# A change to a kernel

A Trainium2 kernel in raw Bass. Each change is traced through the code before it is run; then its result is given, and at the end why.

## The inputs

From the reference program:

~~~python
D_MODEL = 1024
BATCH = 1
SEQ = 1024
DEPTH = 1
GRID_W = 64
EPS = 1e-6
D_MIX = D_MODEL
NA_HEAD_DIM = 64
NA_WIDTH = D_MIX // 2
NA_HEADS = NA_WIDTH // NA_HEAD_DIM
NA_KH = 8
NA_KW = 16
DN_HEAD_DIM = 128
DN_WIDTH = D_MIX - NA_WIDTH
DN_HEADS = DN_WIDTH // DN_HEAD_DIM
DN_CONV = 5
DN_CHUNK = 64
IN_SIZES = (NA_WIDTH,) * 4 + (DN_WIDTH,) * 4 + (DN_HEADS,) * 4
D_IN = sum(IN_SIZES)
MIX_WIDTH = D_MODEL
FNET_WIDTH = MIX_WIDTH // 2
FNET_GROUPS = 4
FNET_GROUP_DIM = FNET_WIDTH // FNET_GROUPS
HEAD_DIM = 64
N_Q_HEADS = (MIX_WIDTH - FNET_WIDTH) // HEAD_DIM
N_KV_HEADS = 2
GQA_GROUP = N_Q_HEADS // N_KV_HEADS
ATTN_WIDTH = N_Q_HEADS * HEAD_DIM
KV_WIDTH = N_KV_HEADS * HEAD_DIM
IN_WIDTH = FNET_WIDTH + ATTN_WIDTH + 2 * KV_WIDTH
D_FF = 2752
AXIS_DIM = HEAD_DIM // 2
ROPE_THETA = 10000.0
Q_BLOCK = 128
_drawn_inputs = setup_inputs
def setup_inputs(seed=0):
    out = dict(first_inputs(seed))
    for name, value in second_inputs(seed + 1).items():
        if name != "x":
            out[name + "_2"] = value
    return out
def setup_inputs(seed=0):
    import zlib
    import numpy as np
    out = dict(_drawn_inputs(seed))
    spreads = {}
    factors = {'norm_w': 4.018,
     'qk_gain_q': 8.0,
     'qk_gain_k': 8.0,
     'rpb': 24.357,
     'dn_norm_w': 6.159,
     'ffn1_norm_2': 2.84,
     'mix_norm_2': 2.731,
     'fnet_b_2': 40.096,
     'q_norm_2': 8.0,
     'k_norm_2': 8.0,
     'ffn2_norm_2': 10.456}
    for name, (base, spread) in spreads.items():
        noise = np.random.default_rng([zlib.crc32(name.encode()), seed]).standard_normal(out[name].shape)
        drawn = base * np.exp(spread * noise) if base else spread * noise
        out[name] = __import__('jax').numpy.asarray(drawn.astype(out[name].dtype))
    for name, factor in factors.items():
        out[name] = (out[name] * factor).astype(out[name].dtype)
    return out
~~~

## The kernel

This version passes the check below. Parts that the changes do not touch are left out, as marked.

~~~python
import itertools
import numpy as np
from contextlib import ExitStack
L = 1024
D = 1024
KC = D // 128
FF = 2752
FT = 22
UNITS = 10
GATE_UP = 3 + 4 * UNITS
DOWN_PRODUCTS = (("P1", "A11", "B11", None), ("P6", "S2", "T2", None), ("P2", "A12", "B21", (0, 1)), ("P7", "S3", "T3", None),
                 ("P5", "S1", "T1", None), ("c22", None, None, (1, 0)), ("P3", "S4", "B22", (0, 0)), ("P4", "A22", "T4", (1, 1)))
# ... lines 13 to 19 left out
FIRST = {p[0]: min(i for i in range(NI) if ITEMS[i][0] == p[0]) for p in DOWN_PRODUCTS}
LAST = {p[0]: max(i for i in range(NI) if ITEMS[i][0] == p[0]) for p in DOWN_PRODUCTS}
PLACES = NI // 2
EXTRA = 3 * UNITS + PLACES
GOES_ON = {"P2": "P1", "P7": "P6", "P3": "P5"}
SUMS_IN = {"P1": "a1", "P2": "a1", "P6": "b1", "P7": "b1", "P5": "a2", "P3": "a2", "c22": "b2", "P4": "b3"}
RIGHT_KINDS = ("B11", "T2", "B21", "T3", "T1", "B22", "T4")
EPS = 1e-6
N_INPROJ = 32
NEG = -1.0e30
IN_ORDER = []
for _c, _rows in enumerate([(12, 8, 24, 16, 0, 4, 20, 28), (24, 16, 0, 4, 8, 20, 12, 28), (24, 16, 0, 4, 8, 20, 12, 28),
                            (24, 16, 0, 4, 20, 28, 8, 12)]):
    IN_ORDER += [_r + _c for _r in _rows]
def const_columns():
# ... lines 35 to 43 stand in the diff
class Sig:
    def __init__(self, sem, step=1):
        self.sem, self.step, self.n, self.value, self.counting = sem, step, [0], {}, True
    def up(self, key):
        self.n[0] += self.step
        if self.counting:
            assert key not in self.value, key
            self.value[key] = self.n[0]
        return self.sem, self.step
# ... lines 53 to 63 left out
    def wait_ge(self, sig, key):
        if self.e is None:
            return
        v = sig.value[key]
        if v > self.seen.get(id(sig.n), 0):
            self.e.wait_ge(sig.sem, v)
            self.seen[id(sig.n)] = v
class Idle:
# ... lines 72 to 74 left out
    tensor_copy = tensor_reduce = tensor_tensor_reduce = reciprocal = memset = dma_start = drain = idle
    preload_act_table_set = then_inc = idle
class Ring:
    def __init__(self, bufs):
        self.bufs, self.at = bufs, {}
# ... lines 80 to 82 left out
    def take(self, key, until):
        i = self.i
        self.i = (i + 1) % len(self.bufs)
        before, self.until[i], self.at[key] = self.until[i], until, i
        return self.bufs[i], before
    def share(self, key, of, until):
        i = self.at[of]
        before, self.until[i], self.at[key] = self.until[i], until, i
# ... lines 91 to 93 left out
def build(nc, A):
    import concourse.bass as bass
    from concourse import mybir
    F = mybir.dt.float32
# ... lines 98 to 101 left out
    MUL, ADD, SUB, MAX = ALU.mult, ALU.add, ALU.subtract, ALU.max
    cols, ncst = const_columns()
# ... lines 104 to 123 left out
    def sb(stack, shape, dt=F, side=None):
        made[0] += 1
        return stack.enter_context(nc.sbuf_tensor(f"t{made[0]}", shape, dt, side=side))
    scr = lambda n, shape: nc.dram_tensor(n, shape, F, kind="Internal").ap()
# ... lines 128 to 131 left out
    grow_d, beta_d = scr("grow_d", (8, L)), scr("beta_d", (8, L))
    x_d, g_d = scr("x_d", (KC, 128, L)), scr("g_d", (7 * UNITS + 4, 128, 512))
    rb_d, wb_d = scr("rb_d", (2, 128, L)), scr("wb_d", (2, 128, L))
    ps = top.enter_context(nc.psum_tensor("ps", [128, 8, 512], F))
    slot = lambda s: ps[:, 2 * s:2 * s + 2, :].rearrange("p a n -> p (a n)")
# ... lines 137 to 151 left out
    cst = sb(top, [128, ncst])
    C = lambda n, i=0, w=1: cst[:, cols[n][0] + i:cols[n][0] + i + w]
    nh = sb(top, [128, 46])
    NH = lambda n, i=0: nh[:, cols[n][0] + i:cols[n][0] + i + 1]
    IDENT = C("ident", 0, 128)
# ... lines 157 to 163 stand in the diff
        return [sb(st, [128, 1024]) for _ in range(NR)], [(sb(st, [128, 1024], R), sb(st, [128, 1024], R))
                                                         for _ in range(NS)]
# ... lines 166 to 173 stand in the diff
    I_ = Tiles()
    with ExitStack() as st:
        I_.raw, I_.sp = weight_buffers(st)
# ... lines 177 to 183 stand in the diff
            I_.t1, I_.g4 = sb(s2, [128, L]), sb(s2, [128, L])
        I_.sql, I_.sqh = sb(st, [128, L], R), sb(st, [128, L], R)
    def attention_buffers(st, T, pair_keys):
        T.P = [[sb(st, [128, L]) for _ in range(2)] for _ in range(2)]
# ... lines 188 to 190 left out
        T.diag, T.scale = sb(st, [128, 2, 4, 128]), sb(st, [128, 512])
# ... lines 192 to 223 left out
        sb(st, [128, 4, 128], side="right")
# ... lines 225 to 233 left out
    B_.raw, B_.sp = weight_buffers(bb)
# ... lines 235 to 246 left out
        F1.S, F1.t = sb(st, [128, 4, L]), sb(st, [128, 3, 512])
# ... lines 248 to 261 left out
    B_.gq = sb(bb, [128, 4, L])
# ... lines 263 to 268 left out
        Q_.scale = sb(st, [128, 512])
# ... lines 270 to 290 left out
    halves = [slice(0, 512), slice(512, 1024)]
    tok = [slice(128 * t, 128 * t + 128) for t in range(8)]
    table = [None]
    def act(e, out, in_, fn, scale=1.0, bias=None):
        if fn in (ACT.Exp, ACT.Ln) and table[0] != "lnexp":
            table[0] = "lnexp"
            e.preload_act_table_set("natural_log_exp_and_others")
        elif fn == ACT.Silu:
            table[0] = "silu"
        if bias is None:
            return e.activation(out, in_, fn, scale=scale)
        return e.activation(out, in_, fn, scale=scale, bias=bias)
    def ts(e, out, a, s1, s2, op0, op1=None):
        if op1 is None:
            return e.tensor_scalar(out, a, s1, None, op0)
        return e.tensor_scalar(out, a, s1, s2, op0, op1)
# ... lines 307 to 313 left out
        for s, key in also:
# ... lines 315 to 340 left out
    def place_free(w, q, half=1):
# ... lines 342 to 349 left out
        if q >= 0:
            w.wait_ge(w_used, q - EXTRA * sum(q >= P.item_place + PLACES for P in (FFN1, FFN2)))
# ... lines 352 to 383 left out
    store_ev, store_tk, row_store = dma("ev", 4), dma("tk"), dma("row", 2)
# ... lines 385 to 389 left out
    for n, row in enumerate(IN_ORDER):
        kind[n] = ("norm" if row < 8 else "v" if row < 12 else "silu" if row < 16
                   else "dq" if row < 20 else "dk" if row < 24 else "dv" if row < 28 else "silu")
    kind_of = lambda n: kind.get(n, "")
    normed = lambda n: kind_of(n) in ("norm", "dq", "dk")
    conved = lambda n: kind_of(n) in ("dq", "dk", "dv")
    steps_in = range(N_INPROJ + 4)
    p_sum, p_turn, p_gate = kinds("p_pe", 3)
    p_lo, p_acc, p_edge, p_y, p_conv, p_var, p_var2, p_norm0, p_norm, p_gd, w0_lo, p_gn = kinds("p_dve", 12)
    p_hi, p_sq, p_silu, p_square, p_sqh, p_ln, p_rs, p_rs2, p_tk, p_ga, w0_hi, p_ones, p_g4 = kinds("p_act", 13)
    p_wgs, p_sql = kinds("p_pool", 2)
# ... lines 401 to 411 stand in the diff
            m.then_inc(*p_sum.up("x"))
        def gate_products():
            w.wait_ge(p_wgs, 0)
            for h in halves:
                for k in range(KC):
                    r = slice(32 * (k % 4), 32 * (k % 4) + 32)
                    m = e.matmul(slot(2)[r, h], I_.wgs[:, k, :], X[:, k, h], start=k < 4, stop=k >= 4)
            m.then_inc(*p_gate.up("parts"))
        def gate_sums():
            buf, before = aside.take("sel", [(p_gd, "a"), (p_ga, "eb")])
# ... lines 422 to 455 stand in the diff
                w.wait_ge(s, key)
            for t in tok:
# ... lines 458 to 464 stand in the diff
            w.wait_ge(p_sql, n)
            ones = I_.bones if kind_of(n) == "norm" else I_.ones
            for h in halves:
                e.matmul(buf[:, h], ones[:], I_.sqh[:, h], start=True, stop=False)
                m = e.matmul(buf[:, h], ones[:], I_.sql[:, h], start=False, stop=True)
            m.then_inc(*p_sum.up(n))
        for n in steps_in:
# ... lines 472 to 477 stand in the diff
                    hi, lo = weights_of(0)
                    for k in range(KC):
                        w.wait_ge(w0_lo, k // 4)
                        w.wait_ge(p_lo, (k, 0))
                        mm3(e, slot(0)[:, halves[0]], (hi[:, tok[k]], lo[:, tok[k]]),
                            (I_.H[:, k, halves[0]], I_.Lo[:, k, halves[0]]), k == 0, k == KC - 1)
                    pe_half(e, w, 1, slot(1)[:, halves[0]], 0, I_.H, I_.Lo, lambda k: [(p_lo, (k, 0))])
                    for k in range(KC):
                        w.wait_ge(p_lo, (k, 1))
                        m = mm3(e, slot(0)[:, halves[1]], (hi[:, tok[k]], lo[:, tok[k]]),
                                (I_.H[:, k, halves[1]], I_.Lo[:, k, halves[1]]), k == 0, k == KC - 1)
                    m.then_inc(*w_used.up(0))
# ... lines 490 to 510 stand in the diff
                turn(n - 2)
            if kind_of(n - 2) == "dv":
                w.wait_ge(p_silu, n - 2)
                turn(n - 2)
            if kind_of(n - 3) == "dk":
                w.wait_ge(p_norm, n - 3)
                turn(n - 3)
    def dve_inproj(e, w):
# ... lines 519 to 531 left out
        for k in range(1, KC):
            w.wait_ge(p_sq, k)
            if k > 1:
                w.wait_ge(p_acc, k - 1)
            e.tensor_tensor(I_.t2[:], I_.t2[:], square_at(k)[:], ADD).then_inc(*p_acc.up(k))
        for b in I_.ev:
            e.memset(b[:, 0:2], 0.0)
# ... lines 539 to 577 stand in the diff
            for d in range(2):
                m = e.tensor_copy(G[:, :, 4 * d:4 * d + 4],
                                  pg[:, 0, 32 * d:32 * d + 32].rearrange("p (t h) -> p t h", t=8))
            m.then_inc(*p_gd.up("G"))
            w.wait_ge(p_gd, "G")
            total = pg[:, 1, 0:64].rearrange("p (t h) -> p t h", t=8)
# ... lines 584 to 599 stand in the diff
                    old = m - 4
                    if kind_of(old) in ("v", "dv", "dk"):
                        w.wait_ge(p_turn, old)
                    if kind_of(old) in ("silu", "norm", "dq", "dk"):
                        w.wait_ge(store_ev[m % 4], old)
                e.tensor_tensor(y_of(m), slot(m % 3), I_.rs[:], MUL).then_inc(*p_y.up(m))
# ... lines 606 to 611 stand in the diff
                    out = I_.cv[:]
                    before = [b for b in range(m) if conved(b)]
                    if before:
                        w.wait_ge(p_silu, before[-1])
                    w.wait_ge(p_y, m)
                    ts(e, out, b[:, 0:L], C("conv", wi), None, MUL).then_inc(*p_conv.up((m, 0)))
                    for i in range(1, 5):
# ... lines 619 to 637 stand in the diff
            w.wait_ge(*((w0_in, "w0") if i == 0 else (w_load[0], 0)))
            act(e, weights_of(0)[0][:, h], raw_of(0)[:, h], ACT.Copy).then_inc(*w0_hi.up(i))
        first_weights(0)
        for i, h in enumerate(halves):
            for k in range(KC):
                w.wait_ge((x_in, x_in1)[i][k], ("x", i))
                act(e, I_.H[:, k, h], X[:, k, h], ACT.Copy, scale=NH("norm1", k)).then_inc(*p_hi.up((k, i)))
# ... lines 645 to 654 left out
        act(e, I_.bones[:], BONES, ACT.Copy).then_inc(*p_ones.up(0))
        w.wait_ge(p_gate, "parts")
        act(e, gate_parts, slot(2), ACT.Copy).then_inc(*p_g4.up(0))
        def factor(out, n, scale, eps):
            w.wait_ge(p_sum, n)
            act(e, I_.t2[:], slot(3), ACT.Ln, scale=scale, bias=C(eps)).then_inc(*p_ln.up(n))
            w.wait_ge(p_ln, n)
            act(e, out, I_.t2[:], ACT.Exp, scale=-0.5).then_inc(*p_rs.up(n))
            w.wait_ge(p_rs, n)
            act(e, I_.t2[:], out, ACT.Square, scale=float(np.sqrt(scale))).then_inc(*p_rs2.up(n))
        def norm_factor(m):
            if normed(m):
                row = IN_ORDER[m]
                scale, eps = {"norm": (1.0, "eps64") if row < 4 else (1.0 / 64, "eps"), "dq": (128.0, "eps128"),
                              "dk": (1.0, "eps")}[kind_of(m)]
# ... lines 670 to 693 stand in the diff
                factor(I_.rs[:], "x", 1.0 / D, "eps")
            if n == N_INPROJ - 5:
                na_large(e, w, 0, "q")
                na_large(e, w, 0, "k")
# ... lines 698 to 700 left out
            if kind_of(m) == "silu":
                w.wait_ge(p_y, m)
                act(e, y_of(m), y_of(m), ACT.Silu).then_inc(*p_silu.up(m))
# ... lines 704 to 716 stand in the diff
                act(e, I_.sqh[:], I_.t1[:], ACT.Copy).then_inc(*p_sqh.up(m))
# ... lines 718 to 724 stand in the diff
                act(e, eg[:], G[:], ACT.Exp).then_inc(*p_ga.up("eg"))
            for m, turned in ((n - 2, kind_of(n - 2) in ("v", "dv")), (n - 3, kind_of(n - 3) == "dk")):
                if turned:
                    w.wait_ge(p_turn, m)
                    if last_tk is not None:
                        w.wait_ge(store_tk, last_tk)
                    act(e, I_.tk[:], slot(3), ACT.Copy).then_inc(*p_tk.up(m))
                    last_tk = m
    def pool_inproj(e, w):
        w.wait_ge(scaled, 0)
        w.wait_ge(wg_in, 0)
        e.tensor_tensor(I_.wgs[:], I_.wg[:], nh[:, 0:KC].unsqueeze(2).to_broadcast([128, KC, 32]),
                        MUL).then_inc(*p_wgs.up(0))
        pool_weights(e, w, 1)
        pool_weights(e, w, 2)
# ... lines 740 to 751 stand in the diff
            for k in range(KC):
                e.dma_start(X[:, k, h], A["xT"][k][:, h]).then_inc(*(x_in, x_in1)[i][k].up(("x", i)))
                if (i, k) == (0, 0):
# ... lines 755 to 761 left out
        for n in steps_in:
# ... lines 763 to 765 left out
            if kind_of(m) == "silu":
                w.wait_ge(p_silu, m)
                e.dma_start(pj[IN_ORDER[m]], y_of(m)).then_inc(*store_ev[m % 4].up(m))
            m = n - 2
            if kind_of(m) in ("v", "dv"):
                w.wait_ge(p_tk, m)
                e.dma_start(pj[IN_ORDER[m]], I_.tk[:]).then_inc(*store_tk.up(m))
            m = n - 3
            if normed(m):
                w.wait_ge(p_norm, m)
                e.dma_start(pj[IN_ORDER[m]], y_of(m)).then_inc(*store_ev[m % 4].up(m))
# ... lines 777 to 790 stand in the diff
                w.wait_ge(p_gate, "parts")
                for i in range(4):
                    sp_na_input(e, w, 0, i)
                for h in range(2):
                    e.dma_start(N_.tab[h][:], A["rpb"][h]).then_inc(*tab_load[h].up(h))
    tile_of = {row: n for n, row in enumerate(IN_ORDER)}
# ... lines 797 to 806 left out
        def __init__(self, T, pairs, bias, name, first=0):
# ... lines 808 to 833 left out
    def pe_attention(e, w, S, operands, aside, beside=lambda i: None):
# ... lines 835 to 854 left out
        def turn_bank(key, until):
            p, before = S.tring.take(key, until)
# ... lines 857 to 859 left out
        def transposes(u, j):
            w.wait_ge(S.exp, (u.i, j))
            for c0 in u.banks:
# ... lines 863 to 866 left out
                m.then_inc(*S.turn.up((u.i, c0, j)))
        def values(two, part):
# ... lines 869 to 871 left out
            if part == 0:
# ... lines 873 to 876 left out
                for j in range(2):
                    w.wait_ge(S.copied[j], u.last)
# ... lines 879 to 915 left out
    def copy_ready(w, S, u, c0, j):
# ... lines 917 to 919 left out
        w.wait_ge(S.turn, (u.i, c0, j))
    def act_attention(e, w, S, aside, beside=lambda i: None):
# ... lines 922 to 928 left out
        def exps(u, j):
            b = S.P(u.i, j)[:, 0:u.nk]
            k = u.i - len(T.P[j])
            if k >= 0:
                w.wait_ge(S.turn, pairs[k].last + (j,))
            if u.i >= 8:
                w.wait_ge(S.part, u.i // 4 - 2)
            w.wait_ge(S.neg, (u.i, j))
# ... lines 937 to 940 left out
        for i in range(n + 4):
# ... lines 942 to 946 left out
            if g is not None:
# ... lines 948 to 950 left out
                act(e, T.scale[:], S.tring["scale", g], ACT.Copy).then_inc(*S.scale.up(g))
# ... lines 952 to 954 left out
    def pool_attention(e, w, S, i):
        g = group_at(S, i, 1)
        if g is not None:
# ... lines 958 to 960 left out
            e.tensor_tensor(S.T.diag[:].rearrange("p j t n -> p (j t) n"),
                            IDENT.unsqueeze(1).to_broadcast([128, 8, 128]),
                            S.sums(g, S.T.parts).unsqueeze(2).to_broadcast([128, 8, 128]), MUL).then_inc(*S.diag.up(g))
    def dve_attention(e, w, S, out, before, aside):
        T, pairs = S.T, S.pairs
        n = len(pairs)
        def tops(u, j):
# ... lines 968 to 971 left out
            if S.bias:
                b = S.P(u.i, j)[:, 0:u.nk]
                k = u.i - len(T.P[j])
                if k >= 0:
                    w.wait_ge(S.turn, pairs[k].last + (j,))
# ... lines 977 to 982 left out
                ts(e, nmx[:, 0:1], nmx[:, 1:2], -1.0, None, MUL).then_inc(*S.neg.up((u.i, j)))
            else:
                e.tensor_reduce(nmx[:, 0:1], p, AX, MAX, negate=True).then_inc(*S.neg.up((u.i, j)))
# ... lines 986 to 990 left out
        for i in range(n + 5):
# ... lines 992 to 995 left out
            if g is not None:
# ... lines 997 to 999 left out
                e.reciprocal(S.sums(g, T.parts), S.sums(g, T.sums)).then_inc(*S.part.up(g))
# ... lines 1001 to 1003 left out
            if g is not None:
                c = slice(512 * (g % 2), 512 * (g % 2) + 512)
                w.wait_ge(S.value, (2 * g + 1, 1))
                w.wait_ge(S.scale, g)
                e.tensor_tensor(out(g // 2)[:, c], S.o, T.scale[:], MUL).then_inc(*S.out.up(g))
# ... lines 1009 to 1019 left out
    NA = Attention(N_, na_pairs, True, "na_")
# ... lines 1021 to 1073 left out
    def sp_na(e, w):
# ... lines 1075 to 1123 left out
        w.wait_ge(NA.turn, na_pairs[-1].last + (0,))
# ... lines 1125 to 1181 left out
    def early_bank(w, i, until):
        p, before = NA.tring.take(("delta", i), until)
        for s, key in before:
# ... lines 1185 to 1199 left out
    def decays(e, w, h):
        for d in range(2):
            w.wait_ge(d_diff, (h, d))
            act(e, D_.D[h][d][:], D_.D[h][d][:], ACT.Exp).then_inc(*d_exp.up((h, d)))
    def act_delta_early(e, w, i):
        if i == 34:
            decays(e, w, 2)
        if early_exp(i):
            h, d = early_exp(i)
            w.wait_ge(d_diff, (h, d))
            act(e, D_.D[h][d][:], D_.D[h][d][:], ACT.Exp).then_inc(*d_exp.up((h, d)))
# ... lines 1211 to 1263 left out
    def blocks(e, w, b):
# ... lines 1265 to 1271 left out
        for j in range(31):
# ... lines 1273 to 1275 left out
            e.tensor_tensor(tmp_b[:, 0:n, 0:k], Wb[:, 0:n, j:j + 1].to_broadcast([128, n, k]),
                            Rb[:, j:j + 1, n:32].to_broadcast([128, n, k]), MUL).then_inc(*i_mul_p.up((b, j)))
# ... lines 1278 to 1280 left out
    def sp_rows(e, w, h):
        for d in range(2):
            for rows, to, loaded in ((grow_d, grow, grow_load), (beta_d, brow, brow_load)):
                e.dma_start(to[h][d][:], rows[hd_of(h, d):hd_of(h, d) + 1, :].to_broadcast([128, L])).then_inc(
# ... lines 1285 to 1329 left out
    def pe_delta(e, w):
        def place(r, key, until):
            p, before = r.take(key, until)
# ... lines 1333 to 1457 left out
    def dve_delta(e, w):
# ... lines 1459 to 1467 left out
        def level(b, unit, r):
# ... lines 1469 to 1497 left out
            if what == "F" and d == 1:
                w.wait_ge(l_x1, key)
                e.tensor_tensor(v8(X_), v8(X_), bcl(beta[:, :, hd_of(h, d)]), MUL).then_inc(*d_tb_v.up((h, d)))
        def scan(b, r, between):
            for n in range(8):
                cs = [(a,) + chain(b, a) for a in range(4)]
                ch = lambda d: n if d == 0 else 7 - n
                for a, h, d in cs:
                    key, t, hd = (h, d, n), ch(d), hd_of(h, d)
                    if n:
                        w.wait_ge(s_p1, key)
                        w.wait_ge(h_load["vt"][h], h)
                        e.scalar_tensor_tensor(r_of(a), r[("1",) + key][:, 0:128], neg[:, t, hd:hd + 1],
                                               D_.vt[h][:, tok[t]], MUL, ADD).then_inc(*s_r.up(key))
# ... lines 1512 to 1534 left out
        def finish(h, part):
            O, var, aux, rs = D_.X[h][0], D_.var[h][:, 0:8], D_.var[h][:, 8:16], D_.var[h][:, 16:24]
            if part == 0:
                w.wait_ge(s_O, (h, 1, 7))
                e.tensor_tensor(O[:], O[:], D_.Y[h][1][:], ADD).then_inc(*o_add.up(h))
            elif part == 1:
                w.wait_ge(o_sq, h)
                e.tensor_reduce(var, v8(D_.D[h][0]), AX, ADD).then_inc(*o_var.up(h))
            elif part == 2:
                w.wait_ge(o_rs2, h)
                w.wait_ge(o_var, h)
                e.scalar_tensor_tensor(aux, var, EPS * 128.0, aux, ADD, MUL).then_inc(*o_f0.up(h))
                w.wait_ge(o_f0, h)
                e.scalar_tensor_tensor(rs, aux, -3.0, rs, ADD, MUL).then_inc(*o_f1.up(h))
# ... lines 1549 to 1572 left out
    def act_delta(e, w):
# ... lines 1574 to 1595 left out
        def scan(b, r, between):
            for n in range(8):
# ... lines 1598 to 1604 left out
                for a in range(4):
                    h, d = chain(b, a)
                    key, t, hd = (h, d, n), n if d == 0 else 7 - n, hd_of(h, d)
                    if n:
                        w.wait_ge(s_po, key)
                        act(e, O_at(h, d)[:, tok[t]], r[("o",) + key][:, 0:128], ACT.Copy,
                            scale=eg[:, t, hd:hd + 1]).then_inc(*s_oa.up(key))
# ... lines 1612 to 1651 left out
        for _ in blocks(e, w, 1):
# ... lines 1653 to 1697 left out
    def pe_slot(w, key, until, of):
        p, before = of.take(key, until)
# ... lines 1700 to 1714 left out
        act(e, temp, p, ACT.Ln, scale=1.0 / D, bias=C("eps")).then_inc(*b_ln.up((stage, s)))
# ... lines 1716 to 1718 left out
        act(e, rs, temp, ACT.Exp, scale=-0.5).then_inc(*b_rs.up((stage, s)))
        w.wait_ge(b_rs, (stage, s))
        act(e, temp, rs, ACT.Square, scale=float(np.sqrt(1.0 / D))).then_inc(*b_rs2.up((stage, s)))
# ... lines 1722 to 1724 left out
        e.scalar_tensor_tensor(temp, banks["sum", stage, s], EPS * D, temp, ADD, MUL).then_inc(*b_f0.up((stage, s)))
# ... lines 1726 to 1860 left out
    class Ffn:
# ... lines 1862 to 1884 left out
        def left_source(self, i):
# ... lines 1886 to 1889 left out
            slot = {"S2": "N", "S4": "N", "S3": "A21", "S1": "A22", "A22": "A12"}.get(left, left)
# ... lines 1891 to 1947 left out
    def pe_ffn(e, w, P):
# ... lines 1949 to 1983 left out
        def down(i, m):
            prod, left, _, k = ITEMS[i]
            key, first, last, on = (P.name, SUMS_IN[prod], m), i == FIRST[prod], i == LAST[prod], prod in GOES_ON
# ... lines 1987 to 2029 left out
        S = lambda i: P.sums(M, i)
# ... lines 2031 to 2080 left out
    def dve_right_sums(e, w, P, p):
        g11, g12, g21, g22 = (P.g(p, i) for i in range(4))
        t1, t2, t4 = (P.sum_slot(i) for i in range(3))
# ... lines 2084 to 2104 left out
        for i, (row, s) in enumerate(to):
# ... lines 2106 to 2110 left out
    SQUARED = [(1, j) for j in range(4)] + [(0, j) for j in range(KC)] + [(1, j) for j in range(4, KC)]
    row_of = lambda s, j: j if s else (j + 4) % KC
    def act_square(e, w, P, s, j):
# ... lines 2114 to 2123 left out
        before = [q for q in SQUARED[:SQUARED.index((s, j))] if q[1]]
# ... lines 2125 to 2127 left out
        st, F_ = P.out.stage, P.F
# ... lines 2129 to 2308 left out
        raw, gh, _ = P.entry(i)
# ... lines 2310 to 2314 left out
        st, F_ = P.out.stage, P.F
# ... lines 2316 to 2417 left out
        src, _ = P.source(at // 14, at % 14)
# ... lines 2419 to 2473 left out
        _, left, what, k = ITEMS[i]
# ... lines 2475 to 2483 left out
    def sp_ffn(e, w, P):
# ... lines 2485 to 2523 left out
        rows = [(row, s) for s in (0, 1) for row in range(KC)]
        for i in range(4, NI):
            sp_item(e, w, P, i)
            for row, s in rows[3 * (i - 5):3 * (i - 4)] if i >= 5 else []:
# ... lines 2528 to 2530 left out
                e.dma_start(X[:, row, halves[s]], x_d[row][:, halves[s]]).then_inc(*x_back[s].up((P.name, row)))
# ... lines 2532 to 2628 left out
    def act_mix2(e, w):
# ... lines 2630 to 2672 left out
        for g in range(4):
            for x in range(2):
                w.wait_ge(z_b, (g, x))
                if x == 0:
                    e.activation(Q_.res[:, g, halves[x]], banks["b", g, x], ACT.Identity,
                                 bias=C("fb", g)).then_inc(*z_res.up((g, x)))
# ... lines 2679 to 2755 left out
    def pool_spread(e, w, g):
# ... lines 2757 to 2766 left out
        e.tensor_tensor(y[:, 512:513], M_.ny_out[:, g:g + 1], C("fb", g), ADD).then_inc(*z_y.up(g))
# ... lines 2768 to 2778 left out
    GQ = Attention(Q_, gqa_pairs, False, "gq_", 1)
    class Normed:
# ... lines 2781 to 2788 left out
        def take(self, w, what, until):
            if self.early:
                return [pe_slot(w, (what, self.c, h), until, banks) for h in range(2)]
            p, before = GQ.sring.take((what, self.c), until)
            for s, k in before:
                w.wait_ge(s, k)
            return [p[:, h] for h in halves]
# ... lines 2796 to 2817 left out
    def act_norm(e, w, N, step):
# ... lines 2819 to 2824 left out
        elif step == 2:
# ... lines 2826 to 2828 left out
            act(e, N.n[:], N.var[:], ACT.Ln, scale=N.scale, bias=C(N.eps)).then_inc(*q_ln.up(c))
        elif step == 3:
            w.wait_ge(q_ln, c)
            act(e, N.sq[:], N.n[:], ACT.Exp, scale=-0.5).then_inc(*q_rs.up(c))
        elif step == 4:
            w.wait_ge(q_rs, c)
            act(e, N.n[:], N.sq[:], ACT.Square, scale=float(np.sqrt(N.scale))).then_inc(*q_rs2.up(c))
# ... lines 2836 to 2840 left out
    def dve_norm(e, w, N, step):
# ... lines 2842 to 2849 left out
        elif step == 5:
            w.wait_ge(q_rs2, c)
            w.wait_ge(q_var, c)
            e.scalar_tensor_tensor(N.n[:], N.var[:], EPS * 64, N.n[:], ADD, MUL).then_inc(*q_f0.up(c))
        elif step == 6:
            w.wait_ge(q_f0, c)
            e.scalar_tensor_tensor(N.sq[:], N.n[:], -3.0, N.sq[:], ADD, MUL).then_inc(*q_f1.up(c))
        elif step == 7:
            w.wait_ge(q_f1, c)
            e.scalar_tensor_tensor(N.n[:], N.raw[:], NH(N.gain), N.sq[:], MUL, MUL).then_inc(*q_n.up(c))
# ... lines 2860 to 2865 left out
        elif step == 9:
            w.wait_ge(q_sin, c)
            w.wait_ge(q_cos, c)
            e.tensor_tensor(N.n[:], N.var[:], N.sq[:], ADD).then_inc(*q_add.up(c))
# ... lines 2870 to 2932 left out
    def dve_result(e, w, s, k):
        x = X[:, k, halves[s]]
        e.scalar_tensor_tensor(x, x, NH("fin", k), B_.rs[:, halves[s]], MUL, MUL).then_inc(*f_out.up((s, k)))
# ... lines 2936 to 2938 left out
    def pe_final(e, w):
# ... lines 2940 to 2943 left out
        e.matmul(p, ONES, temp, start=False, stop=True).then_inc(*b_sum.up(("fin", 1)))
# ... lines 2945 to 2990 left out
    def dve_all(e, w):
        w.wait_ge(consts, 0)
        ts(e, nh[:], cst[:, 0:46], -0.5, None, MUL).then_inc(*scaled.up(0))
# ... lines 2994 to 3020 left out
    def sp_all(e, w):
        e.dma_start(cst[:], A["cst"]).then_inc(*consts.up(0))
# ... lines 3023 to 3085 left out
def _layout(inputs):
    f = np.float32
    I = {k: np.asarray(v) for k, v in inputs.items()}
    cols, ncst = const_columns()
    cst = np.zeros((128, ncst), f)
    def put(name, a):
        at, n = cols[name]
        cst[:, at:at + n] = a
    for name, src in (("norm1", I["norm_w"][0]), ("ffn1", I["ffn1_norm_2"]), ("mixn", I["mix_norm_2"]),
                      ("ffn2", I["ffn2_norm_2"]), ("fin", I["final_norm_2"])):
        put(name, src.reshape(8, 128).T)
    two = lambda a: np.concatenate([a, a])[:, None]
    put("gq", two(I["qk_gain_q"][0]))
    put("gk", two(I["qk_gain_k"][0]))
# ... lines 3100 to 3107 stand in the diff
    put("eps64", 64 * EPS)
    put("eps128", 128 * EPS)
    put("one", 1.0)
    put("ident", np.eye(128, dtype=f))
    put("ones", 1.0)
# ... lines 3113 to 3122 stand in the diff
    w_in = I["w_in"][0]
    gates = np.zeros((D, 32), f)
    g16 = w_in[:, 4096:4112]
    gates[:, 0:4], gates[:, 4:8] = g16[:, 0:4], g16[:, 8:12]
    gates[:, 8:12], gates[:, 12:16] = g16[:, 4:8], g16[:, 12:16]
    wg = gates.reshape(KC, 128, 32).transpose(1, 0, 2).reshape(128, KC * 32)
    parts = [_tiles(w_in[:, :4096])[IN_ORDER], _tiles(I["w_out"][0])]
    def ffn(g, u, d):
        pad = lambda a: np.concatenate([a, np.zeros((D, FT * 128 - FF), f)], 1)
        tg, tu = _tiles(pad(g)), _tiles(pad(u))
        both = _tiles(np.concatenate([g[:, FT * 128 - 128:], u[:, FT * 128 - 128:]], 1))
# ... lines 3134 to 3138 left out
    w2 = I["w_in_2"]
# ... lines 3140 to 3186 left out
    tok = np.arange(L)
# ... lines 3188 to 3213 left out
~~~

## The check

Each version is built for the chip and then run in the instruction-level simulator with its race detector on. The run must end, and the outputs must be finite and agree with the reference within bounds. A version can fail by a data race, a semaphore race, a deadlock, NaN or inf, wrong values, a read of memory that it has not written, or a refusal by the build. The simulator fills memory that was never written with NaN and refuses most reads of bytes that still belong to an earlier tile. The race detector takes semaphore waits and drains, with what follows from them, as order. Queue order serves between TensorE's matmuls and transposes, except in the row-tile case below; on another engine it does not order a compute instruction's write after an earlier compute instruction's read, whatever the distance. It also counts as data races, when nothing orders them, two engines on one PSUM bank and 32-partition quadrant, reads included; two matmuls from different row tiles of one tiling mode into one bank and quadrant; and two Pool instructions in which different Q7 cores both read or both write the same 16 partitions, the cores being counted from each operand's start partition. A wait on an engine's compute instruction covers its earlier compute instructions. Most reads of SBUF or PSUM bytes last written under another tensor's name are refused, padding included.

## Change 1, to the kernel above

~~~diff
--- before.py
+++ after.py
@@ -35,9 +35,9 @@
     cols = {}
     at = 0
     for name, n in [("norm1", 8), ("ffn1", 8), ("mixn", 8), ("ffn2", 8), ("fin", 8), ("gq", 1), ("gk", 1),
-                    ("qn", 1), ("kn", 1), ("dnw", 1), ("one", 1), ("conv", 60), ("alog", 1), ("dtb", 1), ("fb", 4),
+                    ("qn", 1), ("kn", 1), ("dnw", 1), ("one", 1), ("conv", 60), ("alog", 8), ("dtb", 8), ("fb", 4),
                     ("eps", 1), ("eps64", 1), ("eps128", 1),
-                    ("ident", 128), ("ones", 128), ("bones", 128), ("tri", 256), ("sel", 64)]:
+                    ("ident", 128), ("ones", 128), ("bones", 128), ("tri", 256), ("sel", 16)]:
         cols[name] = (at, n)
         at += n
     return cols, at
@@ -157,7 +157,7 @@
     ONES = C("ones", 0, 128)
     BONES = C("bones", 0, 128)
     TRI = [C("tri", 0, 128), C("tri", 128, 128)]
-    SEL = C("sel", 0, 64)
+    SEL = C("sel", 0, 16)
     X = sb(top, [128, KC, L])
     NR, NS, AHEAD = 4, 3, 2
     def weight_buffers(st):
@@ -166,8 +166,9 @@
     class Tiles:
         pass
     gates = ExitStack()
-    beta, G, eg, ed, neg, egl = (sb(gates, [128, 8, 8]) for _ in range(6))
-    gt = sb(gates, [128, 8, 64])
+    eg, ed, neg, egl, gt = (sb(gates, [128, 8, 8]) for _ in range(5))
+    beta_G = sb(gates, [128, 128])
+    beta, G = (beta_G[:, 64 * i:64 * i + 64].rearrange("p (t h) -> p t h", t=8) for i in range(2))
     pre = ExitStack()
     na_tab = [sb(pre, [128, 23 * 64]) for _ in range(2)]
     na_first = tuple(sb(pre, [128, L], R) for _ in range(4))
@@ -177,7 +178,8 @@
         I_.H, I_.Lo = sb(st, [128, KC, L], R), sb(st, [128, KC, L], R)
         I_.ev = [sb(st, [128, L + 4]) for _ in range(4)]
         I_.cv, I_.t2, I_.t3, I_.rf, I_.tk, I_.rs = (sb(st, [128, L]) for _ in range(6))
-        I_.nA, I_.rows = sb(st, [64, 1]), sb(st, [64, 128])
+        I_.nA, I_.rows = sb(st, [128, 8]), sb(st, [128, 128])
+        I_.gp, I_.gb, I_.gx, I_.gm = (sb(st, [128, 8, 8]) for _ in range(4))
         I_.ones, I_.bones = sb(st, [128, 128], R), sb(st, [128, 128], R)
         I_.wg, I_.wgs = sb(st, [128, KC, 32]), sb(st, [128, KC, 32])
         with ExitStack() as s2:
@@ -401,11 +403,11 @@
     aside = ring([slot(3)])
     y_of = lambda n: I_.ev[n % 4][:, 2:L + 2]
     square_at = lambda k: (I_.t2, I_.t1, I_.t3)[0 if k == 0 else 1 + k % 2]
-    gate_parts, gate_rows = I_.g4[:], I_.rf[0:64, :]
+    gate_parts = I_.g4[:]
     def pe_inproj(e, w):
         ready = lambda k: [(p_lo, (k, 1))]
         def factor():
-            buf, before = aside.take("x", [(p_var, "x")])
+            buf, before = aside.take("x", [(p_var2, "x")])
             w.wait_ge(p_acc, KC - 1)
             for h in halves:
                 m = e.matmul(buf[:, h], ONES, I_.t2[:, h], start=True, stop=True)
@@ -422,34 +424,25 @@
             for s, key in before:
                 w.wait_ge(s, key)
             w.wait_ge(p_gn, 0)
-            for h in halves:
-                m = e.matmul(buf[0:64, h], SEL, gate_parts[:, h], start=True, stop=True)
+            for i, t in enumerate(tok):
+                m = e.matmul(buf[:, 16 * i:16 * i + 16], gate_parts[:, t], SEL, start=True, stop=True)
             m.then_inc(*p_gate.up("sel"))
-        def gate_turn():
-            buf, before = aside.take(("turn", "g"), [(p_gd, "gt")])
-            for s, key in before:
-                w.wait_ge(s, key)
-            w.wait_ge(p_gd, "beta")
-            w.wait_ge(p_gd, "g")
-            for i, t in enumerate(tok):
-                m = e.transpose(buf[:, 64 * i:64 * i + 64], gate_rows[:, t], IDENT[0:64, 0:64])
-            m.then_inc(*p_turn.up("g"))
         def gate_cums():
             buf, before = aside.take("cum", [(p_gd, "ed")])
             for s, key in before:
                 w.wait_ge(s, key)
-            w.wait_ge(p_gd, "gt")
+            w.wait_ge(p_gd, "g")
             pg = buf.rearrange("p (a n) -> p a n", a=2)
             for d in range(2):
-                e.matmul(pg[:, 0, 32 * d:32 * d + 32], TRI[d], gt[:, :, 32 + 4 * d:36 + 4 * d],
+                e.matmul(pg[:, 0, 32 * d:32 * d + 32], TRI[d], gt[:, :, 4 * d:4 * d + 4],
                          start=True, stop=True)
-            e.matmul(pg[:, 1, 0:64], ONES, gt[:, :, 32:40], start=True, stop=True).then_inc(*p_gate.up("cum"))
+            e.matmul(pg[:, 1, 0:64], ONES, gt[:], start=True, stop=True).then_inc(*p_gate.up("cum"))
         def gate_back():
             buf, before = aside.take("rows", [(p_gd, "rows")])
             for s, key in before:
                 w.wait_ge(s, key)
             w.wait_ge(p_gd, "G")
-            e.transpose(buf[0:64, 0:128], G[:].rearrange("p t h -> p (t h)"), IDENT).then_inc(*p_gate.up("rows"))
+            e.transpose(buf[:, 0:128], beta_G[:], IDENT).then_inc(*p_gate.up("rows"))
         def turn(n):
             buf, before = aside.take(("turn", n), [(p_tk, n)])
             for s, key in before:
@@ -458,7 +451,7 @@
                 m = e.transpose(buf[:, t], y_of(n)[:, t], IDENT)
             m.then_inc(*p_turn.up(n))
         def normed_sum(n):
-            buf, before = aside.take(("sum", n), [(p_var, n)])
+            buf, before = aside.take(("sum", n), [(p_var2, n)])
             for s, key in before:
                 w.wait_ge(s, key)
             w.wait_ge(p_ones, 0)
@@ -472,6 +465,8 @@
             if n < N_INPROJ:
                 if n == 2:
                     w.wait_ge(p_g4, 0)
+                if n == 3:
+                    gate_sums()
                 if n >= 3:
                     w.wait_ge(p_y, n - 3)
                 if n == 0:
@@ -490,21 +485,15 @@
                     gate_products()
                 elif n > 1:
                     pe_half(e, w, n, slot(n % 3)[:, halves[0]], 0, I_.H, I_.Lo, ready)
-            if n == 3:
-                gate_sums()
-            if n == 5:
-                gate_turn()
-            if n == 6:
+            if n == 4:
                 gate_cums()
-            if normed(n - 2) and n not in (5, 6):
+            if normed(n - 2):
                 normed_sum(n - 2)
             if 0 < n < N_INPROJ:
                 pe_half(e, w, n, slot(n % 3)[:, halves[1]], 1, I_.H, I_.Lo, ready).then_inc(*w_used.up(n))
             if n == 1:
                 factor()
-            if normed(n - 2) and n in (5, 6):
-                normed_sum(n - 2)
-            if n == 7:
+            if n == 4:
                 gate_back()
             if kind_of(n - 2) == "v":
                 w.wait_ge(p_y, n - 2)
@@ -539,39 +528,28 @@
             m = e.memset(b[:, L + 2:L + 4], 0.0)
         m.then_inc(*p_edge.up(0))
         w.wait_ge(p_edge, 0)
-        def variance(n):
-            w.wait_ge(p_ln, n)
-            e.tensor_copy(I_.t3[:], slot(3)).then_inc(*p_var.up(n))
         def factor(out, n, eps):
             w.wait_ge(p_rs2, n)
-            w.wait_ge(p_var, n)
-            e.scalar_tensor_tensor(I_.t2[:], I_.t3[:], eps, I_.t2[:], ADD, MUL).then_inc(*p_var2.up(n))
+            e.scalar_tensor_tensor(I_.t2[:], slot(3), eps, I_.t2[:], ADD, MUL).then_inc(*p_var2.up(n))
             w.wait_ge(p_var2, n)
             e.scalar_tensor_tensor(out, I_.t2[:], -3.0, out, ADD, MUL).then_inc(*p_norm0.up(n))
             w.wait_ge(p_norm0, n)
         def gates_1():
-            gs = slot(3)[0:64, :]
-            w1, w2, w3 = I_.t1[0:64, :], I_.t2[0:64, :], I_.t3[0:64, :]
-            b_, a_ = slice(0, 32), slice(32, 64)
-            w.wait_ge(p_gate, "sel")
-            ts(e, w1[a_, :], gs[a_, :], C("dtb")[a_, :], None, ADD).then_inc(*p_gd.up("a"))
+            gs = slot(3)[:, 0:128].rearrange("p (t i) -> p t i", t=8)
+            w.wait_ge(p_ga, "eb")
+            e.tensor_tensor(I_.gp[:], gs[:, :, 8:16], C("dtb", 0, 8).unsqueeze(1).to_broadcast([128, 8, 8]),
+                            ADD).then_inc(*p_gd.up("a"))
             w.wait_ge(p_gd, "a")
-            ts(e, w3[a_, :], w1[a_, :], 0.0, None, MAX).then_inc(*p_gd.up("max"))
-            w.wait_ge(p_ga, "eb")
-            ts(e, w1[b_, :], w1[b_, :], 1.0, None, ADD).then_inc(*p_gd.up("eb1"))
+            ts(e, I_.gm[:], I_.gp[:], 0.0, None, MAX).then_inc(*p_gd.up("max"))
+            ts(e, I_.gb[:], I_.gb[:], 1.0, None, ADD).then_inc(*p_gd.up("eb1"))
             w.wait_ge(p_gd, "eb1")
-            e.reciprocal(gate_rows[b_, :], w1[b_, :]).then_inc(*p_gd.up("beta"))
+            e.reciprocal(beta, I_.gb[:]).then_inc(*p_gd.up("beta"))
             w.wait_ge(p_ga, "ln")
             w.wait_ge(p_gd, "max")
-            e.tensor_tensor(w3[a_, :], w3[a_, :], w2[a_, :], ADD).then_inc(*p_gd.up("sp"))
+            e.tensor_tensor(I_.gm[:], I_.gm[:], I_.gx[:], ADD).then_inc(*p_gd.up("sp"))
             w.wait_ge(p_gd, "sp")
-            w.wait_ge(p_ga, "nA")
-            ts(e, gate_rows[a_, :], w3[a_, :], I_.nA[a_, :], -1.0, MUL, MUL).then_inc(*p_gd.up("g"))
-        def gates_2():
-            w.wait_ge(p_turn, "g")
-            e.tensor_copy(gt[:], slot(3)[:, 0:512].rearrange("p (t f) -> p t f", t=8)).then_inc(*p_gd.up("gt"))
-            w.wait_ge(p_gd, "gt")
-            e.tensor_copy(beta[:], gt[:, :, 0:8]).then_inc(*p_gd.up("beta_t"))
+            e.scalar_tensor_tensor(gt[:], I_.gm[:], -1.0, I_.nA[:].unsqueeze(1).to_broadcast([128, 8, 8]), MUL,
+                                   MUL).then_inc(*p_gd.up("g"))
         def gates_3():
             w.wait_ge(p_gate, "cum")
             pg = slot(3).rearrange("p (a n) -> p a n", a=2)
@@ -584,16 +562,9 @@
             e.tensor_copy(egl[:], total)
             e.tensor_tensor(ed[:], total, G[:], SUB).then_inc(*p_gd.up("ed"))
         for n in steps_in:
-            m = n - 3
-            if normed(m):
-                row = IN_ORDER[m]
-                factor(I_.rf[:], m, {"norm": 64 * EPS, "dq": EPS, "dk": EPS}[kind_of(m)])
-                gain = -0.5 if kind_of(m) != "norm" else NH("gq" if row < 4 else "gk")
-                e.scalar_tensor_tensor(y_of(m), y_of(m), gain, I_.rf[:], MUL, MUL).then_inc(*p_norm.up(m))
             m = n - 1
             if 0 <= m < N_INPROJ:
                 if m == 0:
-                    variance("x")
                     factor(I_.rs[:], "x", EPS * D)
                 w.wait_ge(w_used, m)
                 if m >= 4:
@@ -606,6 +577,8 @@
                 if m == 0:
                     w.wait_ge(p_g4, 0)
                     e.tensor_tensor(gate_parts, gate_parts, I_.rs[:], MUL).then_inc(*p_gn.up(0))
+                if m == 2:
+                    gates_1()
                 if conved(m):
                     wi = (IN_ORDER[m] - 16) * 5
                     b = I_.ev[m % 4]
@@ -619,19 +592,20 @@
                         w.wait_ge(p_conv, (m, i - 1))
                         e.scalar_tensor_tensor(out, b[:, i:i + L], C("conv", wi + i), out, MUL,
                                                ADD).then_inc(*p_conv.up((m, i)))
-            if n == 3:
-                gates_1()
+            if n == 4:
+                gates_3()
+            m = n - 2
+            if normed(m):
+                row = IN_ORDER[m]
+                factor(I_.rf[:], m, {"norm": 64 * EPS, "dq": EPS, "dk": EPS}[kind_of(m)])
+                gain = -0.5 if kind_of(m) != "norm" else NH("gq" if row < 4 else "gk")
+                e.scalar_tensor_tensor(y_of(m), y_of(m), gain, I_.rf[:], MUL, MUL).then_inc(*p_norm.up(m))
+            if n == 4:
+                w.wait_ge(p_gate, "rows")
+                e.tensor_copy(I_.rows[:], slot(3)[:, 0:128]).then_inc(*p_gd.up("rows"))
             if n == 5:
-                gates_2()
-            if n == 6:
-                gates_3()
-            if normed(n - 2):
-                variance(n - 2)
-            if n == 7:
                 w.wait_ge(p_ga, "eg")
                 ts(e, neg[:], eg[:], -1.0, None, MUL).then_inc(*p_gd.up("neg"))
-                w.wait_ge(p_gate, "rows")
-                e.tensor_copy(I_.rows[:], slot(3)[0:64, 0:128]).then_inc(*p_gd.up("rows"))
     def act_inproj(e, w):
         def first_weights(i):
             h = halves[i]
@@ -670,24 +644,22 @@
                 before = [b for b in range(m) if normed(b)]
                 if before:
                     w.wait_ge(p_norm, before[-1])
-                else:
-                    w.wait_ge(row_store[0], 0)
                 factor(I_.rf[:], m, scale, eps)
         def gates_1():
-            gs = slot(3)[0:64, :]
-            w1, w2 = I_.t1[0:64, :], I_.t2[0:64, :]
-            b_, a_ = slice(0, 32), slice(32, 64)
+            gs = slot(3)[:, 0:128].rearrange("p (t i) -> p t i", t=8)
             w.wait_ge(p_gate, "sel")
-            act(e, w1[b_, :], gs[b_, :], ACT.Exp, scale=-1.0).then_inc(*p_ga.up("eb"))
+            act(e, I_.gb[:], gs[:, :, 0:8], ACT.Exp, scale=-1.0).then_inc(*p_ga.up("eb"))
             w.wait_ge(p_gd, "a")
-            act(e, w2[a_, :], w1[a_, :], ACT.Abs).then_inc(*p_ga.up("abs"))
+            act(e, I_.gx[:], I_.gp[:], ACT.Abs).then_inc(*p_ga.up("abs"))
             w.wait_ge(p_ga, "abs")
-            act(e, w2[a_, :], w2[a_, :], ACT.Exp, scale=-1.0).then_inc(*p_ga.up("ea"))
+            act(e, I_.gx[:], I_.gx[:], ACT.Exp, scale=-1.0).then_inc(*p_ga.up("ea"))
             w.wait_ge(p_ga, "ea")
-            act(e, w2[a_, :], w2[a_, :], ACT.Ln, bias=C("one")[a_, :]).then_inc(*p_ga.up("ln"))
-            act(e, I_.nA[a_, :], C("alog")[a_, :], ACT.Exp).then_inc(*p_ga.up("nA"))
+            act(e, I_.nA[:], C("alog", 0, 8), ACT.Exp)
+            act(e, I_.gx[:], I_.gx[:], ACT.Ln, bias=C("one")).then_inc(*p_ga.up("ln"))
         last = last_tk = None
         for n in steps_in:
+            if n == 3:
+                gates_1()
             if n >= 1 and n + 2 < N_INPROJ:
                 act_weights(e, w, n + 2)
             if n == 1:
@@ -704,13 +676,9 @@
             if conved(m):
                 w.wait_ge(p_conv, (m, 4))
                 act(e, y_of(m), I_.cv[:], ACT.Silu).then_inc(*p_silu.up(m))
-            if n == 3:
-                gates_1()
             if normed(m):
                 w.wait_ge(*((p_y, m) if kind_of(m) == "norm" else (p_silu, m)))
-                if last is None:
-                    w.wait_ge(p_gd, "g")
-                else:
+                if last is not None:
                     w.wait_ge(p_sum, last)
                 act(e, I_.t1[:], y_of(m), ACT.Square).then_inc(*p_square.up(m))
                 w.wait_ge(p_square, m)
@@ -718,7 +686,7 @@
                 last = m
             if not conved(m):
                 norm_factor(n - 2)
-            if n == 6:
+            if n == 4:
                 w.wait_ge(p_gd, "ed")
                 act(e, ed[:], ed[:], ACT.Exp).then_inc(*p_ga.up("ed"))
                 act(e, egl[:], egl[:], ACT.Exp)
@@ -740,12 +708,12 @@
         for n in steps_in:
             if n >= 1 and n + 2 < N_INPROJ:
                 pool_weights(e, w, n + 2)
+            if normed(n - 1):
+                w.wait_ge(p_sqh, n - 1)
+                e.tensor_tensor(I_.sql[:], I_.t1[:], I_.sqh[:].bitcast(F), SUB).then_inc(*p_sql.up(n - 1))
             if n == N_INPROJ - 5:
                 na_small(e, w, 0, "q")
                 na_small(e, w, 0, "k")
-            if normed(n - 1):
-                w.wait_ge(p_sqh, n - 1)
-                e.tensor_tensor(I_.sql[:], I_.t1[:], I_.sqh[:].bitcast(F), SUB).then_inc(*p_sql.up(n - 1))
     def sp_inproj(e, w):
         e.dma_start(raw_of(0)[:, halves[0]], A["wts"][tile_at[0]][:, halves[0]]).then_inc(*w0_in.up("w0"))
         for i, h in enumerate(halves):
@@ -777,14 +745,13 @@
             if kind_of(m) == "dk":
                 w.wait_ge(p_tk, m)
                 e.dma_start(kt_d[IN_ORDER[m] - 20], I_.tk[:]).then_inc(*store_tk.up(m))
-            if n == 4:
-                w.wait_ge(p_gd, "beta")
-                e.dma_start(beta_d[:], gate_rows[0:8, :]).then_inc(*row_store[0].up(0))
-            if n == 7:
+            if n == 5:
                 w.wait_ge(p_gd, "rows")
-                for t in range(8):
-                    e.dma_start(grow_d[:, 128 * t:128 * t + 128], I_.rows[8 * t:8 * t + 8, :]).then_inc(
-                        *row_store[1].up(t))
+                for x, rows in enumerate((beta_d, grow_d)):
+                    for t in range(8):
+                        at = 64 * x + 8 * t
+                        e.dma_start(rows[:, 128 * t:128 * t + 128], I_.rows[at:at + 8, :]).then_inc(
+                            *row_store[x].up(t))
             if n == 20:
                 w.wait_ge(p_lo, (KC - 1, 1))
                 w.wait_ge(p_sq, KC - 1)
@@ -3100,8 +3067,8 @@
     put("qn", two(I["q_norm_2"]))
     put("kn", two(I["k_norm_2"]))
     put("conv", I["conv_w"][0].reshape(5, 12, 128).transpose(2, 1, 0).reshape(128, 60))
-    cst[32:40, cols["alog"][0]] = I["a_log"][0].reshape(8)
-    cst[32:40, cols["dtb"][0]] = I["dt_bias"][0].reshape(8)
+    put("alog", I["a_log"][0].reshape(1, 8))
+    put("dtb", I["dt_bias"][0].reshape(1, 8))
     put("dnw", I["dn_norm_w"][0][:, None])
     put("fb", I["fnet_b_2"].T)
     put("eps", EPS)
@@ -3113,10 +3080,9 @@
     blk = np.arange(128) // 64
     same = blk[:, None] == blk[None, :]
     put("bones", same.astype(f))
-    sel = np.zeros((128, 64), f)
+    sel = np.zeros((128, 16), f)
     for g in range(4):
-        for j in range(8):
-            sel[32 * g + j, j] = sel[32 * g + 8 + j, 32 + j] = 1.0
+        sel[32 * g:32 * g + 16] = np.eye(16, dtype=f)
     put("sel", sel)
     i = np.arange(128)
     put("tri", np.concatenate([i[:, None] <= i[None, :], i[:, None] >= i[None, :]], 1).astype(f))
~~~

### Trace

1. Hunks in order.
- Constants: `alog` and `dtb` become 8 columns, `sel` 16.
- `SEL` narrows.
- `beta` and `G` become views of one `beta_G` [128,128]; `gt` becomes [128,8,8].
- `I_.nA` [128,8], `I_.rows` [128,128]; new `gp, gb, gx, gm`.
- `gate_rows` goes; the "x" factor frees `slot(3)` at `p_var2`.
- `gate_sums` makes 8 matmuls of 16 columns; `gate_turn` goes; `gate_cums` reads the new `gt`; `gate_back` transposes `beta_G`.
- `normed_sum` frees at `p_var2`.
- PE: sums at n=3, cums and back at n=4.
- DVE: `variance` goes, `factor` reads `slot(3)`, the gates are rewritten, the norm moves to n-2.
- ACT: two waits go, gates move to the head of n=3 and to n=4.
- Pool: `p_sql` precedes `na_small`.
- SP: 16 row stores at n=5.
- Layout: broadcast `alog`, `dtb`; eye-shaped `sel`.

2. Constants. `nh` covers columns 0:46: five times 8, then gq, gk, qn, kn, dnw, making 45, then `one`. The growth starts after `conv`, so every `NH` index holds. `put("alog", ...reshape(1, 8))` broadcasts over 128 rows. The change is +14 and -48 columns, so 136 bytes less. The gate tiles go from 3584 to 1792 bytes, and `I_` gains about 1052. The total shrinks.

3. Are the gate numbers the same? `gate_products` leaves partial sums at partitions 32g+j, with j below 16 useful. `sel[32 * g:32 * g + 16] = np.eye(16)` sums the four groups, so output column 16t+j on partition p is gate j of token 128t+p. `gates` puts b in 0:8 and a in 8:16, matching `gs[:, :, 0:8]` and `gs[:, :, 8:16]`. `unsqueeze(1)` broadcasts `dtb` and `nA` over t. The final product is gm * -1 * nA, as before. Eight `start=True` matmuls share one bank. The Trainium skill's PSUM page says the flag clears bits and leaves data, and nothing accumulates later, so the sums stand.

4. Order of `slot(3)` takes. `IN_ORDER` starts 12, 8, 24, 16, 0, 4, 20, 28: silu, v, dv, dq, norm, norm, dk, silu. On PE the takes are n=1 "x"; n=3 "sel", turn(1); n=4 "cum", "rows", turn(2); n=5 sum(3); n=6 sum(4); n=7 sum(5). No normed sum falls at n=4, as tile 2 is dv.

5. Can n=3 lock? PE "sel" needs `p_var2` "x" and `p_gn`, both from DVE at n=1. ACT's `gates_1` opens n=3 and needs "sel", then `p_gd` "a". DVE reaches `gates_1` after y(2), which needs `w_used` 2. DVE waits "eb", gives "a", then waits "ln"; ACT needs nothing after "a" but its own keys. Conv(2) follows on DVE, then silu(2) on ACT. turn(1) needs "a", "eb" and y(1). PE n=4 needs only weights that ACT began at n=2. No cycle.

6. Can n=4 lock? `gate_cums` waits `p_tk` 1 (ACT, end of n=3) and "g". DVE does y(3), conv(3) after silu(2), then `gates_3` on "cum". `gate_back` waits "ed" and "G"; DVE then waits "rows" and copies; turn(2) waits that copy. ACT silu(3), square(3) and sqh(3) need conv(3), and "ed" comes after. `p_tk` 2 ends n=4, and sum(3) at n=5 waits it along with `p_sql` 3 from Pool at n=4. DVE at n=5 needs `p_ga` "eg" from ACT n=4. It closes.

7. Middle trip n=7: PE sum(5) waits `p_var2` 4, from DVE at n=6. ACT norm_factor(5) waits `p_norm` 4, also n=6. DVE does y(6), conv(6), then waits `p_rs2` 5. Conv(6) needs only silu(3), so neither order of ACT's two tasks blocks. Last trips: the last tile, row 15, is silu, and n runs to 35, so every norm at n-2 and dk turn at n-3 still falls inside.

8. Bank conflicts. ACT reads `slot(3)` for "eb", and DVE's reads start after `w.wait_ge(p_ga, "eb")`. PE's next take waits "a" and "eb". In `factor`, ACT's Ln is complete at `p_ln`, which precedes `p_rs2`; DVE reads after `p_rs2`; PE waits `p_var2`. The `scalar_tensor_tensor` has one PSUM tensor input, which is legal.

9. DVE and ACT neighbours in the gates. `gm` "max" precedes "sp" through `w.wait_ge(p_gd, "max")`, and "sp" precedes "g". `gb` is incremented after "eb" and read after "eb1". The `nA` Exp carries no increment, but the later "ln" on ACT covers it. DVE waits "ln" before "g".

10. Removed waits. ACT dropped `row_store[0]` and `p_gd` "g" before `rf` and `t1`. Neither tile now serves the gates. Old readers of `t1` ended by `p_acc` 7, which PE took before `p_sum` "x", which ACT waited. `s2` closes before `sql, sqh`, so those can lie on `t1` and `g4`. Is `g4` dead when sqh(3) is written? Its last read is "sel", and ACT waited `p_gate` "sel" at n=3. `sql` over `t1` is elementwise on one address, and the next square waits `p_sum` of the last tile, which covers that read too.

11. `gate_back` reads all 128 columns. "beta" precedes "G" on the same counter, so the "G" wait covers it. Row 64x+8t+h goes to `beta_d` or `grow_d`, columns 128t, row h, as the SP loop indexes. The DVE copy's "rows" precedes the stores.

12. `row_store[0]` now has eight increments under keys 0 to 7 instead of one under key 0. The wait before the `beta_d` reads is in left-out lines. A key 0 wait there would be too early, but nothing printed shows one.

13. Pool order at n=27: `p_sql` 26 moves ahead of `na_small`, which only advances it; `p_sqh` does not depend on Pool's `na_small` in printed lines. At n=20 the SP waits on `p_lo`, `p_sq` and "parts" all cover readers of `X`, not the resized tiles.

14. Weighing: order, banks, values and first writes close in the printed lines. The riskiest new access is DVE's read of `slot(3)` in `factor`, closed by `p_rs2` before it and `p_var2` after it. The open remainder is the unseen wait on `row_store[0]`. The forecast is a pass.

Verdict before the run: it passes the check (chance of passing: 71 in 100).

### Result

The version passed the check. It also gave the right result on a Trainium2 chip.

## Why change 1 passed

A near version failed with a data race:

~~~text
PsumBankConflict: PSUM bank conflict (core 0): Activation READ(ps) and the earlier DVE READ(ps) both use PSUM bank 6, partitions 0-31, and nothing orders them: the earlier instruction is DVE instruction #41 and engine Activation is only synchronized with DVE instructions through #38.
Prior Instruction I-17241 : DVE TensorTensor wait:S[p_pe]>=3 out=[dt.float32@t40_set:[[64, 128], [1, 64]]] in=[dt.float32@ps_set+3080:[[4096, 128], [16, 8], [1, 8]], dt.float32@t1_set+114:[[785, 128], [0, 8], [1, 8]]] op=AluOpType.add  update:S[p_dve]++1
[cut]
~~~

From that version to this one:

~~~diff
--- before.py
+++ after.py
@@ -537,10 +537,9 @@
         def gates_1():
             gs = slot(3)[:, 0:128].rearrange("p (t i) -> p t i", t=8)
-            w.wait_ge(p_gate, "sel")
+            w.wait_ge(p_ga, "eb")
             e.tensor_tensor(I_.gp[:], gs[:, :, 8:16], C("dtb", 0, 8).unsqueeze(1).to_broadcast([128, 8, 8]),
                             ADD).then_inc(*p_gd.up("a"))
             w.wait_ge(p_gd, "a")
             ts(e, I_.gm[:], I_.gp[:], 0.0, None, MAX).then_inc(*p_gd.up("max"))
-            w.wait_ge(p_ga, "eb")
             ts(e, I_.gb[:], I_.gb[:], 1.0, None, ADD).then_inc(*p_gd.up("eb1"))
             w.wait_ge(p_gd, "eb1")
~~~

The weakest place is `gates_1`, where two engines read the "sel" result in PSUM bank 6. ACT computes `act(e, I_.gb[:], gs[:, :, 0:8], ACT.Exp, scale=-1.0)` after "sel". DVE adds `dtb` to `gs[:, :, 8:16]`. The columns differ, but the bank and all partitions are shared.

The check counts reads on one bank and quadrant as conflicts, and the Trainium skill's PSUM page says ScalarE against VectorE reads collide on trn2 even at disjoint columns. DVE's `w.wait_ge(p_ga, "eb")`, placed ahead of its add, holds that read until ACT's Exp completes. PE's next take of `slot(3)` waits for "a" and "eb".

In the near version DVE opened with `w.wait_ge(p_gate, "sel")` and waited "eb" only before the `I_.gb` increment. The message names DVE's TensorTensor with `wait:S[p_pe]>=3`, reading `ps_set+3080`, which is 6 × 512 + 8: bank 6, column 8. The Activation partner is not printed; it is likely the "eb" Exp, as both needed only "sel". Moving the one wait up orders the pair.

The trace in hindsight. The forecast was right. Step 8 decided it: it closes the shared bank by DVE's wait on "eb". Step 14 ranks `factor`'s read as riskiest, while the near failure lay at the `gates_1` read.

Step 5 is false in "PE n=4 needs only weights that ACT began at n=2": PE there also waits `p_y` 1, and `gate_cums` waits `p_tk` 1 and "g". No cycle follows, since step 6 traces the latter two and DVE gives `p_y` 1 at n=2.

Step 12 rested on left-out lines. The run settles its doubt for the simulator: no race was reported on the eight `row_store[0]` increments.

To carry over. When a change lets ACT and DVE read different columns of one PSUM result that share a bank and quadrant, check that one engine's read waits for the other's completion; a shared wait on the producing matmul does not order the two reads.
